# A change to a kernel

A Trainium2 kernel in Tile. Each change is traced through the code before it is run; then its result is given, and at the end why.

## The inputs

From the reference program:

~~~python
D_MODEL = 1024
BATCH = 1
SEQ = 256
DEPTH = 4
GRID_W = 64
CTX_LEN = 256
N_MIXERS = 4
N_GM = (DEPTH + 3) // 4
N_AT = (DEPTH + 2) // 4
N_HY = (DEPTH + 1) // 4
N_SSD = DEPTH // 4
NORM_EPS = 1e-6
FFN_HIDDEN = -(-8 * D_MODEL // (3 * 256)) * 256
GM_CHUNK = 128
GM_WIDTH = 2 * D_MODEL
GM_GROUPS = 8
AT_HEAD_DIM = 64
AT_Q_HEADS = D_MODEL // AT_HEAD_DIM
AT_KV_HEADS = 4
AT_Q_BLOCK = 128
ROPE_THETA = 10000.0
HY_ORDER = 2
HY_SHORT = 3
HY_BANDS = 16
HY_EMB = 1 + 2 * HY_BANDS
HY_FILT_W = 64
HY_FILT_OUT = 2 * (HY_ORDER - 1) * D_MODEL
HY_TARGET = 1e-2
HY_FAST_PCT = 0.3
HY_SLOW_PCT = 1.5
HY_MAX_DECAY = math.log(HY_TARGET) / HY_FAST_PCT
HY_MIN_DECAY = math.log(HY_TARGET) / HY_SLOW_PCT
SSD_INNER = 2 * D_MODEL
SSD_HEAD_DIM = 64
SSD_HEADS = SSD_INNER // SSD_HEAD_DIM
SSD_GROUPS = 4
SSD_STATE = 128
SSD_CONV = 3
SSD_CHUNK = 128
SSD_CONV_DIM = SSD_INNER + 2 * SSD_GROUPS * SSD_STATE
SSD_PROJ = SSD_INNER + SSD_CONV_DIM + 2 * SSD_HEADS
F32 = jnp.float32
~~~

The reference program's inputs, by name, type and shape:

~~~text
x: float32 [1, 256, 1024]
c: float32 [1, 1024]
ctx: float32 [1, 256, 1024]
c_ctx: float32 [1024]
norm1_g: float32 [4, 1024]
norm2_g: float32 [4, 1024]
mod_w: float32 [4, 1024, 6144]
mod_b: float32 [4, 6144]
ffn_w_in: float32 [4, 1024, 5632]
ffn_w_out: float32 [4, 2816, 1024]
final_g: float32 [1024]
gm_w_in: float32 [1, 1024, 4096]
gm_ln_g: float32 [1, 2048]
gm_ln_b: float32 [1, 2048]
gm_ws: float32 [1, 8, 128, 128]
gm_bs: float32 [1, 8, 128]
gm_w_out: float32 [1, 2048, 1024]
at_w_qkv: float32 [1, 1024, 1536]
at_q_g: float32 [1, 64]
at_k_g: float32 [1, 64]
at_w_out: float32 [1, 1024, 1024]
hy_w_in: float32 [1, 1024, 3072]
hy_conv_w: float32 [1, 3, 3072]
hy_conv_b: float32 [1, 3072]
hy_filt_w1: float32 [1, 33, 64]
hy_filt_b1: float32 [1, 64]
hy_filt_w2: float32 [1, 64, 64]
hy_filt_b2: float32 [1, 64]
hy_filt_w3: float32 [1, 64, 2048]
hy_filt_freq: float32 [1, 64]
hy_skip: float32 [1, 1024]
hy_w_out: float32 [1, 1024, 1024]
ssd_w_in: float32 [1, 1024, 5184]
ssd_conv_w: float32 [1, 3, 3072]
ssd_conv_b: float32 [1, 3072]
ssd_a_log: float32 [1, 2, 32]
ssd_dt_bias: float32 [1, 2, 32]
ssd_d_skip: float32 [1, 32]
ssd_norm_g: float32 [1, 2048]
ssd_w_out: float32 [1, 2048, 1024]
~~~

## The kernel

This version passes the check below. Parts that the changes do not touch are left out, as marked.

~~~python
import math
import numpy as np
import concourse.bass as bass
import concourse.tile as tile
from concourse import mybir
F32 = mybir.dt.float32
BF16 = mybir.dt.bfloat16
F32R = mybir.dt.float32r
I32 = mybir.dt.int32
AF = mybir.ActivationFunctionType
ALU = mybir.AluOpType
AX = mybir.AxisListType
P = 128
D = 1024
KT = D // P
SEQ = 256
CTX = 256
T = SEQ + CTX
DEPTH = 4
EPS = 1e-6
FFN = 2816
FT = FFN // P
GW = 2048
HEADS, KVH, HD = 16, 4, 64
SI = 2048
SG, SN, SH = 4, 128, 32
AHEAD = 100
class Trunk:
    def __init__(self, tc, I, stack):
        self.tc, self.nc, self.I = tc, tc.nc, I
        nc = self.nc
        E = stack.enter_context
        self.cp = E(tc.tile_pool(name="consts", bufs=1))
        self.xp = E(tc.tile_pool(name="xres", bufs=1))
        self.wp = E(tc.tile_pool(name="wring", bufs=3))
        self.mp_guard = tc.tile_pool(name="modw", bufs=3, side="right")
        self.mp = self.mp_guard.__enter__()
        self.hp = E(tc.tile_pool(name="hmod", bufs=1))
        self.tp = E(tc.tile_pool(name="tmp", bufs=2))
        self.pm = E(tc.tile_pool(name="pmm", bufs=8, space=bass.MemoryType.PSUM))
        self.modT, self.G = {}, {}
    def tmp(self, cols=T, dt=F32, tag="t", bufs=4):
        return self.tp.tile([P, cols], dt, tag=tag, bufs=bufs, name=tag)
    def psum(self):
        return self.pm.tile([P, 512], F32, tag="mm", name="mm")
    def load(self, name, shape, pool=None, tag=None):
        t = (pool or self.cp).tile(list(shape), F32, tag=tag or name, name=name)
        (self.nc.gpsimd if pool else self.nc.sync).dma_start(t, self.I[name])
        return t
    def setup(self):
        nc = self.nc
        self.ident = self.load("ident", [P, P])
        self.ones = self.cp.tile([P, P], F32, tag="ones", name="ones")
        nc.vector.memset(self.ones, 1.0)
        cs = self.load("cT", [P, KT, 2])
        self.cst = self.cp.tile([P, KT, 32], F32, tag="cst", name="cst")
        nc.vector.memset(self.cst, 0.0)
        nc.scalar.activation(self.cst[:, :, 0:2], cs, AF.Silu)
        self.cbc = self.mp.tile([P, 2, D], F32, tag="cbc", name="cbc", bufs=1)
        nc.sync.dma_start(self.cbc, self.I["cc"].partition_broadcast(P))
        nc.scalar.activation(self.cbc, self.cbc, AF.Silu)
        self.modb = self.load("modb", [P, DEPTH, 48, 2])
        self.ng = self.load("ng", [P, DEPTH, 2, KT, 2])
        self.fg = self.load("fg", [P, KT])
        self.x = []
        for k in range(KT):
            t = self.xp.tile([P, T], F32, tag=f"x{k}", name=f"x{k}")
            nc.sync.dma_start(t, self.I["xT"][k])
            self.x.append(t)
    def mod_tiles(self, i):
        if i not in self.modT:
            self.modT[i] = self.cp.tile([P, 48, 2], F32, tag="modT", name="modT", bufs=2)
            self.G[i] = self.cp.tile([P, 2, KT, 2], F32, tag="modG", name="modG", bufs=2)
        return self.modT[i], self.G[i]
    def mod_gain(self, i, n):
        m, g = self.mod_tiles(i)
        v = 32 if n else 8
        self.nc.vector.scalar_tensor_tensor(g[:, n], m[:, v:v + 8, :], 1.0, self.ng[:, i, n], ALU.add, ALU.mult)
    def mod_first(self, pool):
        nc = self.nc
        m, g = self.mod_tiles(0)
        ps = self.psum()
        for kt in range(KT):
            for h in range(2):
                w = pool.tile([P, 1024], F32, tag="wm0", name="wm0", bufs=16)
                nc.sync.dma_start(w, self.I["modw0"][kt, h])
                for jj in range(2):
                    j = 2 * h + jj
                    nc.tensor.matmul(ps[32 * j:32 * j + 32, :], self.cst[:, kt, :],
                                     w[:, jj * 512:(jj + 1) * 512], start=(kt == 0), stop=(kt == KT - 1))
        s = self.tmp(tag="t")
        nc.scalar.copy(s, ps)
        pt = self.psum()
        for b in range(4):
            nc.tensor.transpose(pt[:, b * P:(b + 1) * P], s[:, b * P:(b + 1) * P], self.ident)
        nc.vector.tensor_tensor(
            m[:, 0:16, :].rearrange("p (j b) v -> p j b v", j=4),
            pt.rearrange("p (b j v) -> p j b v", b=4, j=4)[:, :, :, 0:2],
            self.modb[:, 0, 0:16, :].rearrange("p (j b) v -> p j b v", j=4), ALU.add)
        self.mod_gain(0, 0)
    def mod(self, i, feats=range(48)):
        nc = self.nc
        m, g = self.mod_tiles(i)
        for f in feats:
            w = self.mp.tile([P, D], F32, tag="wmod", name="wmod", bufs=2)
            nc.sync.dma_start(w, self.I["modwT"][i, f])
            for v in range(2):
                u = self.mp.tile([P, D], BF16, tag="modu", name="modu", bufs=1)
                nc.vector.scalar_tensor_tensor(u, w, 1.0, self.cbc[:, v], ALU.mult, ALU.mult, accum_out=m[:, f, v:v + 1])
            if f % 8 == 7:
                s = slice(f - 7, f + 1)
                nc.vector.tensor_tensor(m[:, s], m[:, s], self.modb[:, i, s], ALU.add)
            if f in (15, 39):
                self.mod_gain(i, f // 32)
    def mod_done(self):
        self.mp_guard.__exit__(None, None, None)
    def vec(self, i, v):
        return self.modT[i][:, v * 8:(v + 1) * 8, :]
    def rsqrt(self, m):
        nc = self.nc
        n = m.shape[-1]
        y = self.tp.tile([P, 2, 8], F32, tag="rs", name="rs", bufs=6)
        t, q = y[:, 0, :n], y[:, 1, :n]
        nc.vector.tensor_scalar(t.bitcast(I32), m.bitcast(I32), 1, None, ALU.logical_shift_right)
        nc.vector.tensor_scalar(t.bitcast(I32), t.bitcast(I32), -1, 0x5F3759DF, ALU.mult, ALU.add)
        for _ in range(3):
            nc.vector.tensor_tensor(q, t, t, ALU.mult)
            nc.vector.scalar_tensor_tensor(q, m, -0.5, q, ALU.mult, ALU.mult)
            nc.vector.scalar_tensor_tensor(t, q, 1.5, t, ALU.add, ALU.mult)
        return t
    def rstd(self, tiles, n, count):
        nc = self.nc
        acc = self.tmp(tag="sqa", bufs=1)[:, :n]
        first = None
        for k, t in enumerate(tiles):
            sq = self.tmp(tag="sq", bufs=2)[:, :n]
            nc.scalar.activation(sq, t, AF.Square)
            if k == 0:
                first = sq
            else:
                nc.vector.tensor_tensor(acc, first if k == 1 else acc, sq, ALU.add)
        ps = self.psum()
        nt = n // P
        for t in range(nt):
            nc.tensor.matmul(ps[:, t:t + 1], acc[:, t * P:(t + 1) * P], self.ones[:, 0:1], start=True, stop=True)
        m = self.tp.tile([P, 8], F32, tag="ms", name="ms", bufs=2)[:, :nt]
        nc.vector.tensor_scalar(m, ps[:, :nt], 1.0 / count, EPS, ALU.mult, ALU.add)
        r = self.rsqrt(m)
        R = self.psum()
        dg = self.tmp(tag="dg", bufs=1)
        for t in range(nt):
            s = slice(t * P, (t + 1) * P)
            nc.vector.tensor_scalar(dg[:, s], self.ident, r[:, t:t + 1], None, ALU.mult)
            nc.tensor.matmul(R[:, s], self.ones, dg[:, s], start=True, stop=True)
        return R[:, :n]
    def normed(self, i, which, c0=0, c1=T):
        nc = self.nc
        R = self.rstd([x[:, c0:c1] for x in self.x], c1 - c0, D)
        sh = self.vec(i, 0 if which == 0 else 3)
        G = self.G[i][:, which]
        H = []
        for k in range(KT):
            hi = self.hp.tile([P, T], F32R, tag=f"hh{k}", name=f"hh{k}")
            lo = self.hp.tile([P, T], F32R, tag=f"hl{k}", name=f"hl{k}")
            t = self.tmp(tag="t")
            nc.vector.tensor_tensor(t[:, c0:c1], self.x[k][:, c0:c1], R, ALU.mult)
            for s in range(c0 // 256, c1 // 256):
                cs = slice(s * 256, s * 256 + 256)
                nc.vector.tensor_scalar(t[:, cs], t[:, cs], G[:, k, s:s + 1], sh[:, k, s:s + 1], ALU.mult, ALU.add)
            nc.scalar.copy(hi[:, c0:c1], t[:, c0:c1])
            (nc.gpsimd if k % 2 else nc.vector).tensor_tensor(lo[:, c0:c1], t[:, c0:c1], hi[:, c0:c1].bitcast(F32),
                                                              ALU.subtract)
            H.append((hi, lo))
        return H
    def split(self, hi, lo, src):
        self.nc.scalar.copy(hi, src)
        return self.nc.vector.tensor_tensor(lo, src, hi.bitcast(F32), ALU.subtract)
    def wpiece(self, ap, cols):
        nc = self.nc
        with self.tc.high_priority(AHEAD):
            raw = self.wp.tile([P, 1024], F32, tag="raw", name="raw")
            nc.sync.dma_start(raw[:, :cols], ap)
            hi = self.wp.tile([P, 1024], F32R, tag="whi", name="whi", bufs=2)
            lo = self.wp.tile([P, 1024], F32R, tag="wlo", name="wlo", bufs=2)
            self.split(hi[:, :cols], lo[:, :cols], raw[:, :cols])
        return hi, lo
    def mm3(self, out, sh, sl, mh, ml, start, stop):
        nc = self.nc
        nc.tensor.matmul(out, sh, mh, start=start, stop=False)
        nc.tensor.matmul(out, sh, ml, start=False, stop=False)
        nc.tensor.matmul(out, sl, mh, start=False, stop=stop)
    def gemm(self, w, nk, groups, rhs, n, evac, mts=2):
        kc = 1024 // (mts * P)
        for g in groups:
            ps = [self.psum() for _ in range(mts)]
            for k0 in range(0, nk, kc):
                kn = min(kc, nk - k0)
                hi, lo = self.wpiece(w[g][:, k0 * mts * P:(k0 + kn) * mts * P], kn * mts * P)
                R = [rhs(k0 + kk) for kk in range(kn)]
                for m in range(mts):
                    for kk in range(kn):
                        k = k0 + kk
                        c = (kk * mts + m) * P
                        rh, rl = R[kk]
                        self.mm3(ps[m][:, :n], hi[:, c:c + P], lo[:, c:c + P], rh, rl, k == 0, k == nk - 1)
            evac(g, [p[:, :n] for p in ps])
    def gemm_tok(self, w, nk, chunks, H, tts, evac):
        for c in chunks:
            ps = [self.psum() for _ in tts]
            for k0 in range(0, nk, 2):
                hi, lo = self.wpiece(w[c][:, k0 * 512:(k0 + 2) * 512], 1024)
                for n, tt in enumerate(tts):
                    for kk in range(2):
                        k = k0 + kk
                        hh, hl = H[k]
                        s = slice(tt * P, (tt + 1) * P)
                        self.mm3(ps[n], hh[:, s], hl[:, s], hi[:, kk * 512:(kk + 1) * 512],
                                 lo[:, kk * 512:(kk + 1) * 512], k == 0, k == nk - 1)
            evac(c, ps)
    def residual(self, i, v, c0, c1):
        nc = self.nc
        gate = self.vec(i, v)
        def evac(g, ps):
            for m in range(len(ps)):
                k = len(ps) * g + m
                for s in range(2):
                    a, b = max(c0, s * 256), min(c1, s * 256 + 256)
                    if a < b:
                        nc.vector.scalar_tensor_tensor(self.x[k][:, a:b], ps[m][:, a - c0:b - c0],
                                                       gate[:, k, s:s + 1], self.x[k][:, a:b], ALU.mult, ALU.add)
        return evac
    def gmlp(self, i):
        nc = self.nc
        GC, NG = 4, 8
        H = self.normed(i, 0)
        with self.tc.tile_pool(name="gmlp", bufs=1, reuse_waits="tile") as gp:
            ld = lambda name, shape: self.load(name, shape, pool=gp)
            wsT = ld("gm_wsT", [P, NG, P])
            lg = ld("gm_g", [P, 16])
            lb = ld("gm_b", [P, 16])
            bs = gp.tile([P, NG, P], F32, tag="bs", name="bs")
            nc.gpsimd.dma_start(bs, self.I["gm_bs"].partition_broadcast(P))
            rs = gp.tile([P, NG, P], F32, tag="rs", name="rs")
            for j in range(2):
                ps = self.psum()
                nc.tensor.matmul(ps, self.ones, wsT[:, 4 * j:4 * j + 4, :].rearrange("p a b -> p (a b)"),
                                 start=True, stop=True)
                nc.scalar.copy(rs[:, 4 * j:4 * j + 4, :].rearrange("p a b -> p (a b)"), ps)
            rest = list(range(16, 48))
            def mod_some(n, ins):
                with self.tc.issue_after(ins.ins):
                    self.mod(i, [rest.pop(0) for _ in range(min(n, len(rest)))])
            V = [gp.tile([P, GW], F32, tag=f"v{t}", name=f"v{t}") for t in range(4)]
            st = [gp.tile([P, 4, 6], F32, tag=f"st{t}", name=f"st{t}") for t in range(4)]
            def evac_v(c, ps):
                for t in range(4):
                    s = V[t][:, c * 512:(c + 1) * 512]
                    nc.scalar.activation(s, ps[t], AF.Gelu)
                    ins = nc.vector.bn_stats(st[t][:, c, :], s)
                mod_some(2, ins)
            self.gemm_tok(self.I["gm_wv"], KT, range(4), H, range(4), evac_v)
            for t in range(4):
                mv = gp.tile([P, 2], F32, tag="mv", name="mv", bufs=2)
                nc.vector.bn_aggr(mv, st[t])
                nc.vector.tensor_scalar(mv[:, 1:2], mv[:, 1:2], EPS, None, ALU.add)
                r = self.rsqrt(mv[:, 1:2])
                for c in range(4):
                    s = V[t][:, c * 512:(c + 1) * 512]
                    nc.vector.tensor_scalar(s, s, mv[:, 0:1], r, ALU.subtract, ALU.mult)
            Y = []
            U = {}
            def mix(c):
                g = c // 2
                ps = self.psum()
                for t in range(4):
                    nc.tensor.matmul(ps[:, t * P:(t + 1) * P], V[t][:, c * P:(c + 1) * P], wsT[:, g, :],
                                     start=True, stop=True)
                tb = gp.tile([P, P], F32, tag="tb", name="tb", bufs=2)
                nc.vector.scalar_tensor_tensor(tb, rs[:, g, :], lb[:, c:c + 1], bs[:, g, :], ALU.mult, ALU.add)
                y = U.pop(c)
                m = self.tmp(tag="t")
                for t in range(4):
                    s = slice(t * P, (t + 1) * P)
                    nc.vector.scalar_tensor_tensor(m[:, s], ps[:, s], lg[:, c:c + 1], tb, ALU.mult, ALU.add)
                Y.append(y)
                return nc.vector.tensor_tensor(y, y, m, ALU.mult)
            def ysplit(k):
                hi = gp.tile([P, T], F32R, tag="yh", name="yh", bufs=3)
                lo = gp.tile([P, T], F32R, tag="yl", name="yl", bufs=3)
                mod_some(1, self.split(hi, lo, Y[k]))
                return hi, lo
            def evac_u(g, ps):
                for m in range(2):
                    c = 2 * g + m
                    U[c] = gp.tile([P, T], F32, tag=f"u{c}", name=f"u{c}")
                    nc.scalar.activation(U[c], ps[m], AF.Gelu)
                if g >= 2:
                    mix(2 * g - 4)
                    mod_some(2, mix(2 * g - 3))
            self.gemm(self.I["gm_wu"], KT, range(8), lambda k: H[k], T, evac_u)
            for c in range(12, 16):
                mix(c)
            self.gemm(self.I["gm_wo"], 16, range(2), ysplit, T, self.residual(i, 2, 0, T), mts=4)
    def attn(self, i):
        nc = self.nc
        H = self.normed(i, 0)
        with self.tc.tile_pool(name="attn", bufs=1, reuse_waits="tile") as ap:
            A = lambda shape, tag, dt=F32, bufs=1: ap.tile(shape, dt, tag=tag, name=tag, bufs=bufs)
            rope = self.load("rope", [P, 2, 2, 32], pool=ap)
            gains, tabs = [], []
            for n in ("at_qg", "at_kg"):
                gt = A([P, 2, 32], "g" + n)
                nc.gpsimd.dma_start(gt, self.I[n].partition_broadcast(P))
                gains.append(gt)
                tt = []
                for t in range(2):
                    c, s = A([P, 2, 32], f"c{n}{t}"), A([P, 2, 32], f"s{n}{t}")
                    nc.vector.tensor_tensor(c, gt, rope[:, 0, t:t + 1, :].to_broadcast([P, 2, 32]), ALU.mult)
                    nc.vector.scalar_tensor_tensor(s[:, 0], gt[:, 1], -1.0, rope[:, 1, t], ALU.mult, ALU.mult)
                    nc.vector.tensor_tensor(s[:, 1], gt[:, 0], rope[:, 1, t], ALU.mult)
                    tt.append((c, s))
                tabs.append(tt)
            qT = [(A([P, T], f"qh{j}", F32R), A([P, T], f"ql{j}", F32R)) for j in range(8)]
            kT = [(A([P, T], f"kh{j}", F32R), A([P, T], f"kl{j}", F32R)) for j in range(KVH)]
            V = [(A([P, KVH, 2, HD], f"vh{t}", F32R), A([P, KVH, 2, HD], f"vl{t}", F32R)) for t in range(4)]
            qs = [A([P, HEADS], f"qs{t}") for t in range(4)]
            def inv_rms(ps, nh):
                sq = self.tmp(tag="sq", bufs=2)[:, :nh * HD]
                nc.scalar.activation(sq, ps, AF.Square)
                m = A([P, 8], "ir", bufs=3)[:, :nh]
                nc.vector.tensor_reduce(m, sq.rearrange("p (h d) -> p h d", h=nh), AX.X, ALU.add)
                nc.vector.tensor_scalar(m, m, 1.0 / HD, EPS, ALU.mult, ALU.add)
                return self.rsqrt(m)
            def rotate(out, ps, which, t, nh):
                o = out.rearrange("p (h a d) -> p h a d", h=nh, a=2)
                x = ps.rearrange("p (h a d) -> p h a d", h=nh, a=2)
                if t < 2:
                    b = gains[which].rearrange("p (h a) d -> p h a d", h=1).to_broadcast([P, nh, 2, 32])
                    nc.vector.tensor_tensor(o, x, b, ALU.mult)
                    return
                c, s = tabs[which][t - 2]
                u = self.tmp(tag="t")[:, :nh * HD]
                w = u.rearrange("p (h a d) -> p h a d", h=nh, a=2)
                nc.vector.tensor_tensor(o, x, c.rearrange("p (h a) d -> p h a d", h=1).to_broadcast([P, nh, 2, 32]),
                                        ALU.mult)
                for a in range(2):
                    nc.vector.tensor_tensor(w[:, :, a, :], x[:, :, 1 - a, :],
                                            s[:, a:a + 1, :].to_broadcast([P, nh, 32]), ALU.mult)
                nc.gpsimd.tensor_tensor(out, out, u, ALU.add)
            def evac(c, ps):
                for t in range(4):
                    cols = slice(t * P, (t + 1) * P)
                    if c < 2:
                        nc.vector.tensor_scalar(qs[t][:, 8 * c:8 * c + 8], inv_rms(ps[t], 8), HD ** -0.5, None, ALU.mult)
                        q = self.tmp(tag="t")
                        rotate(q, ps[t], 0, t, 8)
                        pt = self.psum()
                        for j in range(4):
                            nc.tensor.transpose(pt[:, j * P:(j + 1) * P], q[:, j * P:(j + 1) * P], self.ident)
                        for j in range(4):
                            h, l = qT[4 * c + j]
                            self.split(h[:, cols], l[:, cols], pt[:, j * P:(j + 1) * P])
                    else:
                        kf = self.tmp(tag="t")[:, :256]
                        ir = inv_rms(ps[t][:, :256], KVH)
                        rotate(kf, ps[t][:, :256], 1, t, KVH)
                        kd = self.tmp(tag="t")
                        kd4 = kd.rearrange("p (h a d) -> p h a d", h=KVH, a=2)
                        irb = ir.rearrange("p (h d) -> p h d", d=1).to_broadcast([P, KVH, HD])
                        for a in range(2):
                            nc.vector.tensor_tensor(kd4[:, :, a, :], kf.rearrange("p (h d) -> p h d", h=KVH), irb, ALU.mult)
                        pt = self.psum()
                        for j in range(KVH):
                            nc.tensor.transpose(pt[:, j * P:(j + 1) * P], kd[:, j * P:(j + 1) * P], self.ident)
                        for j in range(KVH):
                            h, l = kT[j]
                            self.split(h[:, cols], l[:, cols], pt[:, j * P:(j + 1) * P])
                        vv = ps[t][:, 256:].rearrange("p (h a d) -> p h a d", h=KVH, a=1).to_broadcast([P, KVH, 2, HD])
                        h, l = V[t]
                        self.split(h, l, vv)
            self.gemm_tok(self.I["at_w"], KT, [2, 0, 1], H, range(4), evac)
            O = []
            def softmax(ps, scale, n):
                m = A([P, 4], "sm", bufs=6)
                nc.vector.tensor_reduce(m[:, 0:1], ps, AX.X, ALU.max)
                nc.vector.scalar_tensor_tensor(m[:, 1:2], m[:, 0:1], -1.0, scale, ALU.mult, ALU.mult)
                p = A([P, T], "p", bufs=4)[:, :n]
                nc.scalar.activation(p, ps, AF.Exp, bias=m[:, 1:2], scale=scale, accum_out=m[:, 2:3])
                nc.vector.reciprocal(m[:, 3:4], m[:, 2:3])
                nc.gpsimd.tensor_scalar(p, p, m[:, 3:4], None, ALU.mult)
                return p
            def turn(parts):
                pt = self.psum()
                for j, b in enumerate(parts):
                    nc.tensor.transpose(pt[:, j * P:(j + 1) * P], b, self.ident)
                h, l = A([P, T], "pth", F32R, 4), A([P, T], "ptl", F32R, 4)
                self.split(h, l, pt)
                return h, l
            def scores(h):
                r = slice(64 * (h % 2), 64 * (h % 2) + 64)
                qh, ql = qT[h // 2]
                kh, kl = kT[h // 4]
                out = []
                pc = self.psum()
                for t in range(4):
                    q = slice(t * P, (t + 1) * P)
                    n = 256 if t < 2 else 512
                    ps = pc[:, t * 256:(t + 1) * 256] if t < 2 else self.psum()
                    self.mm3(ps, qh[r, q], ql[r, q], kh[r, :n], kl[r, :n], True, True)
                    out.append(softmax(ps, qs[t][:, h:h + 1], n))
                return out
            def attend(h, p, o):
                r = slice(64 * (h % 2), 64 * (h % 2) + 64)
                b = lambda t, k: p[t][:, k * P:(k + 1) * P]
                kv = h // 4
                ps = self.psum()
                for q0, nk, ts in ((0, 2, (0, 1)), (256, 4, (2, 3))):
                    for k0 in range(0, nk, 2):
                        th, tl = turn([b(t, k) for k in (k0, k0 + 1) for t in ts])
                        for k in (k0, k0 + 1):
                            s = slice((k - k0) * 256, (k - k0) * 256 + 256)
                            vh, vl = [v[:, kv].rearrange("p a d -> p (a d)") for v in V[k]]
                            self.mm3(ps[:, q0:q0 + 256], vh, vl, th[:, s], tl[:, s], k == 0, k == nk - 1)
                self.split(o[0][r], o[1][r], ps[r])
            prev = None
            for h in range(HEADS + 1):
                cur = scores(h) if h < HEADS else None
                if prev is not None:
                    if (h - 1) % 2 == 0:
                        j = (h - 1) // 2
                        O.append((self.hp.tile([P, T], F32R, tag=f"hh{j}", name=f"oh{j}"),
                                  self.hp.tile([P, T], F32R, tag=f"hl{j}", name=f"ol{j}")))
# ... lines 433 to 435 left out
    def dwconv(self, out, ps, w, b, streams):
        nc = self.nc
        nc.scalar.activation(out, ps, AF.Identity, bias=b, scale=w[:, 1:2])
        o = out.rearrange("p (s t) -> p s t", s=streams)
        x = ps.rearrange("p (s t) -> p s t", s=streams)
        nc.vector.scalar_tensor_tensor(o[:, :, 1:], x[:, :, :255], w[:, 0:1], o[:, :, 1:], ALU.mult, ALU.add)
        nc.vector.scalar_tensor_tensor(o[:, :, :255], x[:, :, 1:], w[:, 2:3], o[:, :, :255], ALU.mult, ALU.add)
    def sine(self, out, ps, bias, freq, pool):
        nc = self.nc
        a = pool.tile([64, SEQ], F32, tag="sa", name="sa")
        k = pool.tile([64, SEQ], F32, tag="sk", name="sk")
        nc.vector.tensor_scalar(a, ps, bias, freq, ALU.add, ALU.mult)
        nc.vector.tensor_scalar(k, a, 1.0 / (2.0 * math.pi), 12582912.0, ALU.mult, ALU.add)
        nc.vector.tensor_scalar(k, k, -12582912.0, None, ALU.add)
        nc.vector.scalar_tensor_tensor(a, k, -6.28125, a, ALU.mult, ALU.add)
        nc.vector.scalar_tensor_tensor(a, k, -(2.0 * math.pi - 6.28125), a, ALU.mult, ALU.add)
        nc.vector.tensor_scalar(a, a, 3.1415925, -3.1415925, ALU.min, ALU.max)
        nc.scalar.activation(out, a, AF.Sin)
    def hyena(self, i):
        nc = self.nc
        I = self.I
        tc = self.tc
        with tc.tile_pool(name="hyA", bufs=1, reuse_waits="tile") as pa:
            cw = self.load("hy_cw", [P, 24, 3], pool=pa)
            cb = self.load("hy_cb", [P, 24], pool=pa)
            F = [pa.tile([P, 2, 512], F32R, tag=f"F{e}", name=f"F{e}") for e in "hl"]
            G = [pa.tile([P, 4, 256], F32R, tag=f"G{e}", name=f"G{e}") for e in "hl"]
            for M, name in ((F, "hy_F"), (G, "hy_G")):
                raw = self.wp.tile([P, 1024], F32, tag="raw", name="raw")
                nc.sync.dma_start(raw, I[name])
                self.split(M[0].rearrange("p a b -> p (a b)"), M[1].rearrange("p a b -> p (a b)"), raw)
            Kc = [[pa.tile([P, D], F32, tag=f"K{c}{f}", name=f"K{c}{f}") for f in range(2)] for c in range(2)]
            def dft(ps, c, f, src):
                s = slice((2 * c + f) * P, (2 * c + f + 1) * P)
                for tt in range(2):
                    self.mm3(ps, F[0][:, tt, s], F[1][:, tt, s], src[tt][0], src[tt][1], tt == 0, tt == 1)
            with tc.tile_pool(name="hyF", bufs=1, reuse_waits="tile") as pf:
                ft = pf.tile([33, SEQ], F32, tag="ft", name="ft")
                w1 = pf.tile([33, 64], F32, tag="w1", name="w1")
                w2 = pf.tile([64, 64], F32, tag="w2", name="w2")
                w3 = pf.tile([64, 2 * D], F32, tag="w3", name="w3")
                fv = pf.tile([64, 3], F32, tag="fv", name="fv")
                for t, n in ((ft, "hy_ft"), (w1, "hy_w1"), (w2, "hy_w2"), (w3, "hy_w3"), (fv, "hy_fv")):
                    nc.gpsimd.dma_start(t, I[n])
                dec = self.load("hy_dec", [P, 2, D], pool=pf)
                sk = pf.tile([1, D], F32, tag="sk_", name="sk_")
                nc.gpsimd.dma_start(sk, I["hy_sk"])
                h1 = pf.tile([64, SEQ], F32, tag="h1", name="h1")
                h2 = pf.tile([64, SEQ], F32, tag="h2", name="h2")
                ps = self.psum()
                nc.tensor.matmul(ps[:64, :SEQ], w1, ft, start=True, stop=True)
                self.sine(h1, ps[:64, :SEQ], fv[:, 0:1], fv[:, 2:3], pf)
                ps = self.psum()
                nc.tensor.matmul(ps[:64, :SEQ], w2, h1, start=True, stop=True)
                self.sine(h2, ps[:64, :SEQ], fv[:, 1:2], fv[:, 2:3], pf)
                for c in range(2):
                    cc = slice(c * 512, c * 512 + 512)
                    taps = []
                    for tt in range(2):
                        kk = []
                        for d in range(2):
                            ps = self.psum()
                            nc.tensor.matmul(ps, h2[:, tt * P:(tt + 1) * P], w3[:, d * D + c * 512:d * D + c * 512 + 512],
                                             start=True, stop=True)
                            k = pf.tile([P, 512], F32, tag=f"k{d}", name=f"k{d}")
                            nc.vector.tensor_tensor(k, ps, dec[:, tt, cc], ALU.mult)
                            if tt == 0 and d == 0:
                                nc.vector.tensor_tensor(k[0:1, :], k[0:1, :], sk[:, cc], ALU.add)
                            if tt == 0 and d == 1:
                                nc.vector.memset(k[0:1, :], 0.0)
                            kk.append(k)
                        two = []
                        for n, op in enumerate((ALU.add, ALU.subtract)):
                            ks = self.tmp(tag="t")
                            nc.vector.tensor_tensor(ks, kk[0], kk[1], op)
                            hl = [pf.tile([P, 512], F32R, tag=f"ks{n}{tt}{e}", name=f"ks{n}{tt}{e}") for e in "hl"]
                            self.split(hl[0], hl[1], ks)
                            two.append(hl)
                        taps.append(two)
# ... lines 515 to 519 left out
            H = self.normed(i, 0)
            with tc.tile_pool(name="hyB", bufs=1, reuse_waits="tile") as pb:
                B = lambda tag, dt=F32, bufs=1: pb.tile([P, T], dt, tag=tag, name=tag, bufs=bufs)
                U = {}
                Y = [B(f"y{k}") for k in range(KT)]
                rhs = lambda k: H[k]
                def evac_u(g, ps):
                    c = self.tmp(tag="t")
                    U[g] = B("u", bufs=5)
                    self.dwconv(c, ps[0], cw[:, 8 + g], cb[:, 8 + g:9 + g], 2)
                    self.dwconv(U[g], ps[1], cw[:, 16 + g], cb[:, 16 + g:17 + g], 2)
                    nc.gpsimd.tensor_tensor(U[g], U[g], c, ALU.mult)
                def conv(cc):
# ... lines 533 to 535 left out
                    for s in range(2):
# ... lines 537 to 545 left out
                        Z = [None] * 4
# ... lines 547 to 565 left out
                def evac_0(g, ps):
                    for m in range(2):
                        k = 2 * g + m
                        c = self.tmp(tag="t")
                        self.dwconv(c, ps[m], cw[:, k], cb[:, k:k + 1], 2)
                        nc.gpsimd.tensor_tensor(Y[k], Y[k], c, ALU.mult)
# ... lines 572 to 576 left out
                Z = []
                for k in range(KT):
                    hl = (self.hp.tile([P, T], F32R, tag=f"hh{k}", name=f"zh{k}"),
                          self.hp.tile([P, T], F32R, tag=f"hl{k}", name=f"zl{k}"))
# ... lines 581 to 587 left out
        nc.scalar.activation(e, e, AF.Exp, scale=-1.0)
# ... lines 589 to 598 left out
    def ssd(self, i):
        nc, I, tc = self.nc, self.I, self.tc
        NX = SI // P
        H = self.normed(i, 0)
        full = lambda k: H[k]
        lat = lambda k: (H[k][0][:, CTX:], H[k][1][:, CTX:])
        with tc.tile_pool(name="ssd", bufs=1, reuse_waits="tile") as sp, \
                tc.tile_pool(name="ssdD", bufs=1, space=bass.MemoryType.DRAM) as dp:
            A = lambda shape, tag, bufs=1, dt=F32: sp.tile(shape, dt, tag=tag, name=tag, bufs=bufs)
# ... lines 608 to 620 left out
            rows = dp.tile([64, SEQ], F32, name="rows")
# ... lines 622 to 657 left out
            BF = [A([P, T], f"bf{g}") for g in range(SG)]
            BT = [A([P, SG * SN], f"bt{t}") for t in range(4)]
            CF = [A([P, SEQ], f"cf{g}") for g in range(SG)]
            def conv_silu(out, ps, j, streams):
                c = self.tmp(tag="t")[:, :256 * streams]
                self.dwconv(c, ps, cw[:, j], cb[:, j:j + 1], streams)
                nc.scalar.activation(out, c, AF.Silu)
            def evac_b(g, ps):
                for m in range(2):
                    conv_silu(BF[2 * g + m], ps[m], 16 + 2 * g + m, 2)
                if g == 1:
                    for t in range(4):
                        pt = self.psum()
                        for j in range(SG):
                            nc.tensor.transpose(pt[:, j * P:(j + 1) * P], BF[j][:, t * P:(t + 1) * P], self.ident)
                        nc.scalar.copy(BT[t], pt)
            def evac_c(g, ps):
                for m in range(2):
                    conv_silu(CF[2 * g + m], ps[m], 20 + 2 * g + m, 1)
            XF, ZF, YN = {}, {}, {}
            XT = [A([P, 4, 512], "xt", bufs=2) for _ in range(SG)]
# ... lines 679 to 692 left out
            def evac_z(g, ps):
                for m in range(2):
                    ZF[2 * g + m] = A([P, SEQ], "zf", bufs=5)
                    nc.scalar.activation(ZF[2 * g + m], ps[m], AF.Silu)
            def per_head(ap, n):
                return ap.rearrange("p (h d) -> p h d", d=1).to_broadcast([P, 8, n])
            def heads(ap):
                return ap.rearrange("p (h d) -> p h d", h=8)
            hsl = lambda g: [slice(32 * d + 8 * g, 32 * d + 8 * g + 8) for d in range(2)]
            def weights(g):
                M = []
# ... lines 704 to 727 left out
            def scan(g, M):
                hs = hsl(g)
                xt = [XT[g][:, t] for t in range(4)]
                def state(ps, d, ts):
                    for n, t in enumerate(ts):
                        xw = A([P, 512], "xw", bufs=2)
                        nc.gpsimd.tensor_tensor(heads(xw), heads(xt[t]), per_head(wst[:, t, hs[d]], HD), ALU.mult)
                        nc.tensor.matmul(ps, BT[t][:, g * SN:(g + 1) * SN], xw, start=(n == 0), stop=(n == len(ts) - 1))
# ... lines 736 to 774 left out
                R = self.rstd(ys, SEQ, 512)
# ... lines 776 to 782 left out
            for g in range(SG):
                M = weights(g)
# ... lines 785 to 787 left out
            Y = []
            for k in range(KT):
                h = self.hp.tile([P, 2, SEQ], F32R, tag=f"hh{k}", name=f"yh{k}")
                l = self.hp.tile([P, 2, SEQ], F32R, tag=f"hl{k}", name=f"yl{k}")
# ... lines 792 to 795 left out
    def final(self, out):
        nc = self.nc
        R = self.rstd([x[:, CTX:] for x in self.x], SEQ, D)
        for k in range(KT):
            y = self.tmp(tag="t")[:, :SEQ]
            nc.vector.scalar_tensor_tensor(y, self.x[k][:, CTX:], self.fg[:, k:k + 1], R, ALU.mult, ALU.mult)
            nc.sync.dma_start(out[k], y)
    def ffn(self, i, c0=0, c1=T):
# ... lines 804 to 806 left out
        H = self.normed(i, 1, c0, c1)
        with self.tc.tile_pool(name=f"ffn{i}", bufs=1, reuse_waits="tile") as ap:
            A = []
            def evac(g, ps):
                sg = self.tmp(tag="t")[:, :n]
                nc.scalar.activation(sg, ps[0], AF.Silu)
                ins = nc.vector.tensor_tensor(sg, ps[1], sg, ALU.mult)
                with self.tc.issue_after(ins.ins):
                    self.mod(i + 1, [rest.pop(0) for _ in range(min(3, len(rest)))])
                hi = ap.tile([P, n], F32R, tag=f"ah{g}", name=f"ah{g}")
                lo = ap.tile([P, n], F32R, tag=f"al{g}", name=f"al{g}")
                self.split(hi, lo, sg)
                A.append((hi, lo))
            self.gemm(self.I["ffn_in"][i], KT, range(FT), lambda k: (H[k][0][:, c0:c1], H[k][1][:, c0:c1]), n, evac)
            self.gemm(self.I["ffn_out"][i], FT, range(4), lambda k: A[k], n, self.residual(i, 5, c0, c1))
def feat_layout(w, cols):
    k = w.shape[0] // P
    out = []
    for c in cols:
        out.append(w[:, c].reshape(k, P, len(c)).transpose(1, 0, 2).reshape(P, -1))
    return np.ascontiguousarray(np.stack(out))
def rope_tables():
    f = np.float32
    t = np.arange(SEQ)
    inv = f(10000.0) ** (-np.arange(16, dtype=f) / f(16))
    ang = np.concatenate([(t // 64).astype(f)[:, None] * inv, (t % 64).astype(f)[:, None] * inv], -1)
    cs = np.stack([np.cos(ang), np.sin(ang)], 0).astype(f)
    return np.ascontiguousarray(cs.reshape(2, 2, P, 32).transpose(2, 0, 1, 3))
def hyena_tables():
# ... lines 836 to 839 left out
    F = fw.reshape(2, P, 512).transpose(1, 0, 2).reshape(P, 1024).astype(f)
    G = (fw.T / 256.0).reshape(4, P, 256).transpose(1, 0, 2).reshape(P, 1024).astype(f)
# ... lines 842 to 851 left out
def host(inp):
    g = lambda n: np.asarray(inp[n])
    A = {}
# ... lines 855 to 913 left out
def trunk(tc, I, stages):
    from contextlib import ExitStack
    with ExitStack() as stack:
        K = Trunk(tc, I, stack)
        K.setup()
        stages(K)
def whole(K, out):
    with K.tc.tile_pool(name="start", bufs=1, reuse_waits="tile") as pool:
        K.mod_first(pool)
    for i, mixer in enumerate((K.gmlp, K.attn, K.hyena, K.ssd)):
        if i == DEPTH - 1:
            K.mod_done()
        mixer(i)
        K.ffn(i, CTX if i == DEPTH - 1 else 0)
    K.final(out)
def kernel(**inputs):
# ... lines 930 to 933 left out
    I = {n: nc.dram_tensor(f"in_{n}", a.shape, mybir.dt.from_np(a.dtype), kind="ExternalInput").ap()
         for n, a in arrays.items()}
    out = nc.dram_tensor("out_0_dram", (KT, P, SEQ), F32, kind="ExternalOutput").ap()
# ... lines 937 to 942 left out
~~~

## The check

Each version is built for the chip and then run in the instruction-level simulator with its race detector on. The run must end, and the outputs must be finite and agree with the reference within bounds. A version can fail by a data race, a semaphore race, a deadlock, NaN or inf, wrong values, a read of memory that it has not written, or a refusal by the build. The simulator fills memory that was never written with NaN and refuses most reads of bytes that still belong to an earlier tile. Tile gives a tile its slot at its first write; tiles of one tag take their slots in the order in which the code first writes them, while other ready work may be reordered; a deadlock over slots is found when the kernel is built. The race detector takes semaphore waits and drains, with what follows from them, as order. Queue order serves between TensorE's matmuls and transposes, except in the row-tile case below; on another engine it does not order a compute instruction's write after an earlier compute instruction's read, whatever the distance. It also counts as data races, when nothing orders them, two engines on one PSUM bank and 32-partition quadrant, reads included; two matmuls from different row tiles of one tiling mode into one bank and quadrant; and two Pool instructions in which different Q7 cores both read or both write the same 16 partitions, the cores being counted from each operand's start partition. A wait on an engine's compute instruction covers its earlier compute instructions. Most reads of SBUF or PSUM bytes last written under another tensor's name are refused, padding included.

## Change 1, to the kernel above

~~~diff
--- before.py
+++ after.py
@@ -119,7 +119,7 @@
     def rsqrt(self, m):
         nc = self.nc
         n = m.shape[-1]
-        y = self.tp.tile([P, 2, 8], F32, tag="rs", name="rs", bufs=6)
+        y = self.tp.tile([P, 2, 32], F32, tag="rs", name="rs", bufs=4)
         t, q = y[:, 0, :n], y[:, 1, :n]
         nc.vector.tensor_scalar(t.bitcast(I32), m.bitcast(I32), 1, None, ALU.logical_shift_right)
         nc.vector.tensor_scalar(t.bitcast(I32), t.bitcast(I32), -1, 0x5F3759DF, ALU.mult, ALU.add)
@@ -257,7 +257,7 @@
                     s = V[t][:, c * 512:(c + 1) * 512]
                     nc.scalar.activation(s, ps[t], AF.Gelu)
                     ins = nc.vector.bn_stats(st[t][:, c, :], s)
-                mod_some(2, ins)
+                mod_some(5, ins)
             self.gemm_tok(self.I["gm_wv"], KT, range(4), H, range(4), evac_v)
             for t in range(4):
                 mv = gp.tile([P, 2], F32, tag="mv", name="mv", bufs=2)
@@ -296,7 +296,7 @@
                     nc.scalar.activation(U[c], ps[m], AF.Gelu)
                 if g >= 2:
                     mix(2 * g - 4)
-                    mod_some(2, mix(2 * g - 3))
+                    mod_some(1, mix(2 * g - 3))
             self.gemm(self.I["gm_wu"], KT, range(8), lambda k: H[k], T, evac_u)
             for c in range(12, 16):
                 mix(c)
@@ -306,7 +306,8 @@
         H = self.normed(i, 0)
         with self.tc.tile_pool(name="attn", bufs=1, reuse_waits="tile") as ap:
             A = lambda shape, tag, dt=F32, bufs=1: ap.tile(shape, dt, tag=tag, name=tag, bufs=bufs)
-            rope = self.load("rope", [P, 2, 2, 32], pool=ap)
+            rope = A([P, 256], "p256", bufs=4)[:, :128].rearrange("p (a b c) -> p a b c", a=2, b=2)
+            nc.gpsimd.dma_start(rope, self.I["rope"])
             gains, tabs = [], []
             for n in ("at_qg", "at_kg"):
                 gt = A([P, 2, 32], "g" + n)
@@ -320,17 +321,14 @@
                     nc.vector.tensor_tensor(s[:, 1], gt[:, 0], rope[:, 1, t], ALU.mult)
                     tt.append((c, s))
                 tabs.append(tt)
-            qT = [(A([P, T], f"qh{j}", F32R), A([P, T], f"ql{j}", F32R)) for j in range(8)]
+            qT = [A([P, 4, T], f"q{j}", F32R) for j in range(4)]
             kT = [(A([P, T], f"kh{j}", F32R), A([P, T], f"kl{j}", F32R)) for j in range(KVH)]
             V = [(A([P, KVH, 2, HD], f"vh{t}", F32R), A([P, KVH, 2, HD], f"vl{t}", F32R)) for t in range(4)]
-            qs = [A([P, HEADS], f"qs{t}") for t in range(4)]
-            def inv_rms(ps, nh):
+            qs = A([P, 2, 8, 4], "qs")
+            def sums(m, ps, nh):
                 sq = self.tmp(tag="sq", bufs=2)[:, :nh * HD]
                 nc.scalar.activation(sq, ps, AF.Square)
-                m = A([P, 8], "ir", bufs=3)[:, :nh]
                 nc.vector.tensor_reduce(m, sq.rearrange("p (h d) -> p h d", h=nh), AX.X, ALU.add)
-                nc.vector.tensor_scalar(m, m, 1.0 / HD, EPS, ALU.mult, ALU.add)
-                return self.rsqrt(m)
             def rotate(out, ps, which, t, nh):
                 o = out.rearrange("p (h a d) -> p h a d", h=nh, a=2)
                 x = ps.rearrange("p (h a d) -> p h a d", h=nh, a=2)
@@ -346,68 +344,88 @@
                 for a in range(2):
                     nc.vector.tensor_tensor(w[:, :, a, :], x[:, :, 1 - a, :],
                                             s[:, a:a + 1, :].to_broadcast([P, nh, 32]), ALU.mult)
-                nc.gpsimd.tensor_tensor(out, out, u, ALU.add)
+                nc.vector.tensor_tensor(out, out, u, ALU.add)
             def evac(c, ps):
+                nh = 8 if c < 2 else KVH
+                m = A([P, nh, 4], "m4", bufs=2)
+                rot = []
                 for t in range(4):
-                    cols = slice(t * P, (t + 1) * P)
-                    if c < 2:
-                        nc.vector.tensor_scalar(qs[t][:, 8 * c:8 * c + 8], inv_rms(ps[t], 8), HD ** -0.5, None, ALU.mult)
-                        q = self.tmp(tag="t")
-                        rotate(q, ps[t], 0, t, 8)
+                    p = ps[t][:, :nh * HD]
+                    sums(m[:, :, t], p, nh)
+                    rot.append(self.tmp(tag="t") if c < 2 else A([P, T], "p512", bufs=4)[:, :KVH * HD])
+                    rotate(rot[t], p, 0 if c < 2 else 1, t, nh)
+                    if c == 2:
+                        vv = ps[t][:, 256:].rearrange("p (h a d) -> p h a d", h=KVH, a=1).to_broadcast([P, KVH, 2, HD])
+                        self.split(V[t][0], V[t][1], vv)
+                    else:
+                        cols = slice(t * P, (t + 1) * P)
                         pt = self.psum()
                         for j in range(4):
-                            nc.tensor.transpose(pt[:, j * P:(j + 1) * P], q[:, j * P:(j + 1) * P], self.ident)
-                        for j in range(4):
-                            h, l = qT[4 * c + j]
-                            self.split(h[:, cols], l[:, cols], pt[:, j * P:(j + 1) * P])
-                    else:
-                        kf = self.tmp(tag="t")[:, :256]
-                        ir = inv_rms(ps[t][:, :256], KVH)
-                        rotate(kf, ps[t][:, :256], 1, t, KVH)
-                        kd = self.tmp(tag="t")
-                        kd4 = kd.rearrange("p (h a d) -> p h a d", h=KVH, a=2)
-                        irb = ir.rearrange("p (h d) -> p h d", d=1).to_broadcast([P, KVH, HD])
-                        for a in range(2):
-                            nc.vector.tensor_tensor(kd4[:, :, a, :], kf.rearrange("p (h d) -> p h d", h=KVH), irb, ALU.mult)
-                        pt = self.psum()
-                        for j in range(KVH):
-                            nc.tensor.transpose(pt[:, j * P:(j + 1) * P], kd[:, j * P:(j + 1) * P], self.ident)
-                        for j in range(KVH):
-                            h, l = kT[j]
-                            self.split(h[:, cols], l[:, cols], pt[:, j * P:(j + 1) * P])
-                        vv = ps[t][:, 256:].rearrange("p (h a d) -> p h a d", h=KVH, a=1).to_broadcast([P, KVH, 2, HD])
-                        h, l = V[t]
-                        self.split(h, l, vv)
+                            nc.tensor.transpose(pt[:, j * P:(j + 1) * P], rot[t][:, j * P:(j + 1) * P], self.ident)
+                        p4 = pt.rearrange("p (h t) -> p h t", h=4)
+                        for o in range(2):
+                            u, w = slice(64 * o, 64 * o + 64), slice(64 - 64 * o, 128 - 64 * o)
+                            q = qT[2 * c + o][:, :, cols]
+                            nc.scalar.copy(q[u], p4[u])
+                            nc.vector.tensor_tensor(q[w], p4[u], q[u].bitcast(F32), ALU.subtract)
+                nc.vector.tensor_scalar(m, m, 1.0 / HD, EPS, ALU.mult, ALU.add)
+                r = self.rsqrt(m.rearrange("p h t -> p (h t)")).rearrange("p (h t) -> p h t", t=4)
+                if c < 2:
+                    nc.vector.tensor_scalar(qs[:, c], r, HD ** -0.5, None, ALU.mult)
+                    return
+                for t in range(4):
+                    kd = self.tmp(tag="t")
+                    kd4 = kd.rearrange("p (h a d) -> p h a d", h=KVH, a=2)
+                    irb = r[:, :, t:t + 1].to_broadcast([P, KVH, HD])
+                    for a in range(2):
+                        nc.vector.tensor_tensor(kd4[:, :, a, :], rot[t].rearrange("p (h d) -> p h d", h=KVH), irb, ALU.mult)
+                    pt = self.psum()
+                    cols = slice(t * P, (t + 1) * P)
+                    for j in range(KVH):
+                        nc.tensor.transpose(pt[:, j * P:(j + 1) * P], kd[:, j * P:(j + 1) * P], self.ident)
+                    for j in range(KVH):
+                        h, l = kT[j]
+                        self.split(h[:, cols], l[:, cols], pt[:, j * P:(j + 1) * P])
             self.gemm_tok(self.I["at_w"], KT, [2, 0, 1], H, range(4), evac)
             O = []
-            def softmax(ps, scale, n):
-                m = A([P, 4], "sm", bufs=6)
-                nc.vector.tensor_reduce(m[:, 0:1], ps, AX.X, ALU.max)
-                nc.vector.scalar_tensor_tensor(m[:, 1:2], m[:, 0:1], -1.0, scale, ALU.mult, ALU.mult)
-                p = A([P, T], "p", bufs=4)[:, :n]
-                nc.scalar.activation(p, ps, AF.Exp, bias=m[:, 1:2], scale=scale, accum_out=m[:, 2:3])
-                nc.vector.reciprocal(m[:, 3:4], m[:, 2:3])
-                nc.gpsimd.tensor_scalar(p, p, m[:, 3:4], None, ALU.mult)
-                return p
             def turn(parts):
                 pt = self.psum()
                 for j, b in enumerate(parts):
                     nc.tensor.transpose(pt[:, j * P:(j + 1) * P], b, self.ident)
-                h, l = A([P, T], "pth", F32R, 4), A([P, T], "ptl", F32R, 4)
+                h, l = A([P, T], "pth", F32R, 3), A([P, T], "ptl", F32R, 3)
                 self.split(h, l, pt)
                 return h, l
             def scores(h):
-                r = slice(64 * (h % 2), 64 * (h % 2) + 64)
-                qh, ql = qT[h // 2]
+                q = qT[2 * (h // 8) + h % 2][:, h % 8 // 2]
                 kh, kl = kT[h // 4]
-                out = []
+                sc = qs[:, h // 8, h % 8]
+                m = A([P, 4, 4], "sm", bufs=4)
+                ps = []
                 pc = self.psum()
                 for t in range(4):
-                    q = slice(t * P, (t + 1) * P)
+                    qq = q[:, t * P:(t + 1) * P]
                     n = 256 if t < 2 else 512
-                    ps = pc[:, t * 256:(t + 1) * 256] if t < 2 else self.psum()
-                    self.mm3(ps, qh[r, q], ql[r, q], kh[r, :n], kl[r, :n], True, True)
-                    out.append(softmax(ps, qs[t][:, h:h + 1], n))
+                    p = pc[:, t * 256:(t + 1) * 256] if t < 2 else self.psum()
+                    nc.tensor.matmul(p, qq, kh[:, :n], start=True, stop=False)
+                    nc.tensor.matmul(p, qq, kl[:, :n], start=False, stop=True)
+                    ps.append(p)
+                nc.vector.tensor_reduce(m[:, 0, 0:2], pc.rearrange("p (t k) -> p t k", t=2), AX.X, ALU.max)
+                for t in (2, 3):
+                    nc.vector.tensor_reduce(m[:, 0, t:t + 1], ps[t], AX.X, ALU.max)
+                nc.vector.scalar_tensor_tensor(m[:, 1], m[:, 0], -1.0, sc, ALU.mult, ALU.mult)
+                out = []
+                for t in range(4):
+                    n = 256 if t < 2 else 512
+                    p = A([P, n], f"p{n}", bufs=4)
+                    nc.scalar.activation(p, ps[t], AF.Exp, bias=m[:, 1, t:t + 1], scale=sc[:, t:t + 1],
+                                         accum_out=m[:, 2, t:t + 1])
+                    out.append(p)
+                nc.vector.reciprocal(m[:, 3], m[:, 2])
+                for t in range(4):
+                    if t == 3:
+                        nc.scalar.mul(out[t], out[t], m[:, 3, t:t + 1])
+                    else:
+                        nc.vector.tensor_scalar(out[t], out[t], m[:, 3, t:t + 1], None, ALU.mult)
                 return out
             def attend(h, p, o):
                 r = slice(64 * (h % 2), 64 * (h % 2) + 64)
~~~

### Trace

1. The hunks, in order.
 - `rsqrt`: tag `rs` goes from `[P, 2, 8]` with 6 slots to `[P, 2, 32]` with 4.
 - `evac_v`: `mod_some(2, ins)` becomes 5. `evac_u`: 2 becomes 1.
 - `rope` moves into tag `p256`, first 128 columns.
 - `qT` becomes four `[P, 4, T]` F32R tiles, `qs` one `[P, 2, 8, 4]`, and `inv_rms` becomes `sums`, writing strided columns.
 - `rotate`: its last add moves from Pool to VectorE.
 - `evac`: statistics batched over t in `m4`, unnormalised K in tag `p512`, Q stored as stacked halves.
 - `softmax` folds into `scores`: two K=128 matmuls, tags `p256`/`p512`, `sm` as `[P, 4, 4]`. `pth`/`ptl` go from 4 to 3 slots.

2. `rs`. Does a caller exceed 32 columns or hold more than 4 results? `evac` passes 8*4 = 32 for Q and 4*4 = 16 for K; `rstd` passes at most 4; gmlp passes 1. The printed callers consume one result before asking for another. The K result lives through four `kd` trips, with no other `rsqrt` call among them. `y[:, 0, :n]` and `y[:, 1, :n]` are each written before they are read.

3. `mod_some`. `rest` holds 32 features, 16 to 47. `evac_v` now takes 4*5 = 20 (16..35), `evac_u` for g = 2..7 takes 6 (36..41), and `ysplit` takes the last 6 of its 32 calls. Old count: 8 + 12 + 12 = 32. Is any gate read too soon? `residual(i, 2, ...)` reads features 16..23; feature 23 is traced in the second `evac_v` call, so its bias add precedes the read. Feature 39 still triggers `mod_gain(i, 1)` after 32..39. Could five features around two `wmod` slots lock? The third load needs the first feature's two `scalar_tensor_tensor` instructions done, and these need `ins`, their own load and the one `modu` slot, which the previous one frees. `ins` needs the current chunk's matmuls, whose loads are traced earlier. No edge returns.

4. `rope`. The slice has 128 columns, and `(a b c)` with a=2, b=2 gives c=32, the old shape. The DMA writes all 128, and only those are read while building `tabs`. A later `p256` tile reuses the slot after that release, and Exp writes its full 256 columns first.

5. `evac`, c = 2, the first chunk run. `m` is `[P, 4, 4]`; trips t = 0..3 write `m[:, :, t]` by a reduce of `[P, 4, 64]`. All 16 values exist before the `tensor_scalar`. Four `p512` tiles are live in 4 slots, each written and read only in columns 0..255. `rotate` uses `u` for t = 2, 3; `kd` then takes tag `t` in turn. `irb` is `r[:, :, t:t+1]`, `[P, 4, 1]` broadcast to 64: the per-head scale for token tile t. Both copies a = 0, 1 are written, so each K head occupies rows 0..63 and again 64..127 after the transpose.

6. `evac`, c = 0 and 1. Transpose block j holds heads 8c+2j in rows 0..63 and 8c+2j+1 in rows 64..127. For o=0, `q[u]` is rows 0..63 = hi and `q[w]` rows 64..127 = lo of the even head. For o=1, hi is in rows 64..127 and lo in rows 0..63. Is a VectorE output at partition 64 from inputs at 0 legal? Both inputs start on the same partition, one in PSUM and one in SBUF, and only the output differs. The Trainium skill's Vector page tracks input and output start quadrants separately, and its hang condition needs two SBUF inputs in different quadrants; here there is one. The subtract waits for the copy through `q[u]`. A ScalarE copy for o=1 touches bank quadrants 2..3 while the o=0 subtract reads 0..1; these are disjoint, and Tile orders same-bank pairs anyway.

7. The product. For h = 13: `qT[2*1 + 1][:, 2]`, j = 2, c = 1, o = 1, giving 8+4+1 = 13. h = 0 gives `qT[0][:, 0]` and h = 15 gives `qT[3][:, 3]`. With K=128 against duplicated `kh`, the sum is (hi + lo)·kh; the second matmul adds (hi + lo)·kl. The dropped third matmul is therefore covered, with one extra small term. Whichever half holds lo does not matter.

8. PSUM flags in `pc`. t=0 opens columns 0..255 and finishes its second matmul before t=1 starts. The t=1 `start=True` clears the bank's bits, not data, per the Trainium skill's PSUM page. No later matmul adds to t=0's half. `p2` and `p3` have their own banks.

9. Softmax. The reduce over `[P, 2, 256]` fills `m[:, 0, 0:2]`; two more fill 2 and 3. `m[:, 1]` is minus max times `sc`, all `[P, 4]`. `sc = qs[:, h//8, h%8]` matches `m[:, :, t]` with head h%8. The four Exp instructions write all of `m[:, 2]` before the reciprocal. Exp cannot meet the reduces on a bank, since its bias depends on all of them. `nc.scalar.mul` takes a `[P, 1]` operand; ScalarE's scale accepts a per-partition pointer.

10. Rings. Head h holds two `p256` and two `p512` tiles, and head h-1 the same: 4 of 4 each. `scores(h+1)` comes after `attend(h-1)`, which releases one pair. `attend` reads `p[t]` for t < 2 only at k = 0, 1, inside 256 columns. It makes three turns, each consumed at once, so 3 `pth` slots suffice. PSUM needs 3 for scores plus up to 4 for attend, within 8. `sm` is one tile per head. The call lines inside the loop are left out.

11. Does removing Pool's work drop an order? The add now follows the VectorE products into `out` and `u`; Tile generates the waits. Both SBUF inputs start at partition 0. The `p` scalings likewise depend on the reciprocal and feed transposes.

12. Space in attn, bytes per partition. Consts 5216, xres 16384, wring 28672, modw 18432, hmod 32768, tmp 17472: 118944. Pool: gains 512, tables 2048, qT 32768, kT 16384, V 16384, p256 4096, p512 8192, pth/ptl 12288, `qs` + `m4` + `sm` 768: 93440. Sum 212384 against 208 KiB = 212992, leaving 608. The old sum is 212032, so growth is 352. gmlp comes to about 210656 and ffn to 209056. Printed hyena tiles are well below; parts of hyena and ssd are left out, and their growth is 640.

13. Forecast: no fault follows from the printed lines. The riskiest new access is the cross-half write `q[w]` read as a full K=128 stationary operand; `kd4[:, :, a, :]` for both a closes it by duplicating K. The remaining doubt is the 608-byte margin. A pass is expected.

Verdict before the run: it passes the check (chance of passing: 86 in 100).

### Result

The version passed the check.

## Why change 1 passed

A near version was refused by the build:

~~~text
ValueError: Not enough space for pool "attn" with 95.75 kb per partition, max_allocated=0 in MemoryType.SB. There was 91.6875 kb per partition left
  Pool allocated at kernel.py:307
  line 955, in kernel: trunk(tc, I, lambda K: whole(K, out))
  line 933, in trunk: with ExitStack() as stack:
~~~

From that version to this one:

~~~diff
--- before.py
+++ after.py
@@ -307,5 +307,6 @@
         with self.tc.tile_pool(name="attn", bufs=1, reuse_waits="tile") as ap:
             A = lambda shape, tag, dt=F32, bufs=1: ap.tile(shape, dt, tag=tag, name=tag, bufs=bufs)
-            rope = self.load("rope", [P, 2, 2, 32], pool=ap)
+            rope = A([P, 256], "p256", bufs=4)[:, :128].rearrange("p (a b c) -> p a b c", a=2, b=2)
+            nc.gpsimd.dma_start(rope, self.I["rope"])
             gains, tabs = [], []
             for n in ("at_qg", "at_kg"):
@@ -352,5 +353,5 @@
                     p = ps[t][:, :nh * HD]
                     sums(m[:, :, t], p, nh)
-                    rot.append(self.tmp(tag="t")[:, :nh * HD])
+                    rot.append(self.tmp(tag="t") if c < 2 else A([P, T], "p512", bufs=4)[:, :KVH * HD])
                     rotate(rot[t], p, 0 if c < 2 else 1, t, nh)
                     if c == 2:
@@ -392,5 +393,5 @@
                 for j, b in enumerate(parts):
                     nc.tensor.transpose(pt[:, j * P:(j + 1) * P], b, self.ident)
-                h, l = A([P, T], "pth", F32R, 4), A([P, T], "ptl", F32R, 4)
+                h, l = A([P, T], "pth", F32R, 3), A([P, T], "ptl", F32R, 3)
                 self.split(h, l, pt)
                 return h, l
~~~

The easiest place to break was SBUF space for pool `attn`. The message reports 95.75 KiB wanted (98048 bytes per partition) and 91.6875 KiB left (93888), so the near version was 4160 bytes over.

Two edits close that. `A([P, T], "pth", F32R, 3), A([P, T], "ptl", F32R, 3)` drops one 2048-byte slot from each tag: 4096 bytes. `rope = A([P, 256], "p256", bufs=4)[:, :128]` puts the table in a slot already counted, in place of a 512-byte tile of its own. Together they save 4608, so the pool needs 93440 and 448 bytes remain.

Neither edit suffices alone: with only the `pth`/`ptl` cut the pool needs 93952, 64 too many; with only the `rope` move, 97536. Those two variants were not run.

The sharing is sound because `rope` is read only while the tables are built, and each later `p256` tile is fully written by Exp. Three slots suffice because `attend` consumes each `turn` at once. The deciding rule, that a pool must fit in what the open pools leave, comes from the message; slots times tile size per tag comes from the code.

On a chip. No chip run of this version is shown, and a pass in the simulator leaves that open.

The trace in hindsight. The forecast was right, and step 12 decided it: its pool sum, 93440 bytes, agrees exactly with the message once 4608 is taken off 98048.

Step 12 is false at "leaving 608", and step 13 repeats "608-byte margin": 93888 − 93440 = 448. The printed outer pools do sum to 118944, which predicts 94048 left; the message gives 93888, and the printed lines do not explain the 160 bytes.

Step 3 is false at "the last 6 of its 32 calls": `mod_some(1, ...)` pops on each call until `rest` is empty, so the first six `ysplit` calls take features 42 to 47.

Step 10's order of heads rested partly on the left-out loop lines. The pass settles the space doubt for all pools, hyena and ssd included.

To carry over. When a change enlarges or regroups tiles in a nearly full pool, sum slots times bytes for each tag in that pool and in every pool open around it, and treat a margin of a few hundred bytes as uncertain where lines are left out. When a small tile moves into a larger ring's slot, check that its last read comes before the slot's reuse and that the next tile is fully written.
